# Order of the TensorE waits for gathered expert rows in `add_tokens`

A Trainium2 kernel in raw Bass, reviewed for correctness before it was run.

## The reference

~~~python
import jax, jax.numpy as jnp
from jax import lax
import numpy as np
D_MODEL = 1024
BATCH = 1
SEQ = 512
DEPTH = 2
DEC_BATCH = 1
DEC_SEQ = 32
PAST_LEN = 256
CHUNK = 64
D_MIX = D_MODEL
D_POOL = D_MIX // 4
POOL_WINDOWS = (2, 4, 8, 16)
POOL_GROUP = D_POOL // len(POOL_WINDOWS)
POOL_HIST = max(POOL_WINDOWS) - 1
D_CONF = (D_MIX - D_POOL) // 2
CONF_WIDTH = 31
D_SC = D_MIX - D_POOL - D_CONF
SC_WIDTH = 3
D_IN = D_POOL + 2 * D_CONF + 3 * D_SC
PEER_HEADS = 8
PEER_NKEYS = 128
PEER_EXPERTS = PEER_NKEYS * PEER_NKEYS
PEER_TOPK = 16
PEER_DKEY = 128
PEER_DHALF = PEER_DKEY // 2
PEER_BLOCK = 128
EPS = 1e-6
kernel_name = 'hybrid_pool_conformer_shortconv_peer_step'
def rms_norm(x, g):
    xf = x.astype(jnp.float32)
    y = xf * lax.rsqrt(jnp.mean(xf * xf, axis=-1, keepdims=True) + EPS)
    return (y * g.astype(jnp.float32)).astype(x.dtype)
def layer_norm(x, g, b):
    xf = x.astype(jnp.float32)
    mu = jnp.mean(xf, axis=-1, keepdims=True)
    var = jnp.mean(jnp.square(xf - mu), axis=-1, keepdims=True)
    y = (xf - mu) * lax.rsqrt(var + EPS)
    return (y * g.astype(jnp.float32) + b.astype(jnp.float32)).astype(x.dtype)
def causal_depthwise(z, hist, w):
    width = w.shape[0]
    zp = jnp.concatenate([hist.astype(z.dtype), z], axis=1)
    y = lax.conv_general_dilated(zp, w[:, None, :].astype(z.dtype), window_strides=(1,), padding='VALID',
                                 dimension_numbers=('NWC', 'WIO', 'NWC'), feature_group_count=z.shape[-1])
    return y, zp[:, zp.shape[1] - (width - 1):]
def pool_mixer(u, hist, start, w_pool, scale):
    bsz, L, _ = u.shape
    up = jnp.concatenate([hist.astype(u.dtype), u], axis=1)
    csp = jnp.pad(jnp.cumsum(up.astype(jnp.float32), axis=1), ((0, 0), (1, 0), (0, 0)))
    pos = jnp.arange(L, dtype=jnp.float32) + start
    off = POOL_HIST + 1
    parts = []
    for g, w in enumerate(POOL_WINDOWS):
        sl = slice(g * POOL_GROUP, (g + 1) * POOL_GROUP)
        s = csp[:, off:off + L, sl] - csp[:, off - w:off - w + L, sl]
        cnt = jnp.minimum(pos + 1.0, float(w))
        parts.append(s / cnt[None, :, None])
    mean = jnp.concatenate(parts, axis=-1)
    d = (mean - u.astype(jnp.float32)).astype(u.dtype).reshape(bsz, L, len(POOL_WINDOWS), POOL_GROUP)
    y = jnp.einsum('blgc,gcd->blgd', d, w_pool).reshape(bsz, L, D_POOL) * scale
    return y, up[:, up.shape[1] - POOL_HIST:]
def mixer(h, hist_pool, hist_dw, hist_sc, start, w_in, w_pool, pool_scale, w_dw, b_dw, ln_g, ln_b, w_sc, w_out):
    p = h @ w_in
    cuts = [D_POOL, D_POOL + D_CONF, D_POOL + 2 * D_CONF, D_POOL + 2 * D_CONF + D_SC, D_POOL + 2 * D_CONF + 2 * D_SC]
    u_pool, c_val, c_gate, s_h, s_b, s_c = jnp.split(p, cuts, axis=-1)
    y_a, nh_pool = pool_mixer(u_pool, hist_pool, start, w_pool, pool_scale)
    z = c_val * jax.nn.sigmoid(c_gate)
    zc, nh_dw = causal_depthwise(z, hist_dw, w_dw)
    y_b = jax.nn.silu(layer_norm(zc + b_dw, ln_g, ln_b))
    ys, nh_sc = causal_depthwise(s_c * s_h, hist_sc, w_sc)
    y_c = s_b * ys
    out = jnp.concatenate([y_a, y_b, y_c], axis=-1) @ w_out
    return out, nh_pool, nh_dw, nh_sc
def peer(h, w_q, sub_keys, expert_u, expert_v):
    bsz, L, D = h.shape
    T = bsz * L
    t = h.reshape(T, D)
    q = (t @ w_q).reshape(T, PEER_HEADS, 2, PEER_DHALF)
    s = jnp.einsum('thpd,hpnd->thpn', q, sub_keys)
    ts, ti = lax.top_k(s, PEER_TOPK)
    cand_s = (ts[:, :, 0, :, None] + ts[:, :, 1, None, :]).reshape(T, PEER_HEADS, PEER_TOPK * PEER_TOPK)
    cand_i = (ti[:, :, 0, :, None] * PEER_NKEYS + ti[:, :, 1, None, :]).reshape(T, PEER_HEADS, PEER_TOPK * PEER_TOPK)
    best_s, best_j = lax.top_k(cand_s, PEER_TOPK)
    ids = jnp.take_along_axis(cand_i, best_j, axis=-1)
    gates = jax.nn.softmax(best_s.astype(jnp.float32), axis=-1).astype(h.dtype)
    blk = min(PEER_BLOCK, T)
    nblk = -(-T // blk)
    pad = nblk * blk - T
    tb = jnp.pad(t, ((0, pad), (0, 0))).reshape(nblk, blk, D)
    ib = jnp.pad(ids, ((0, pad), (0, 0), (0, 0))).reshape(nblk, blk, PEER_HEADS, PEER_TOPK)
    gb = jnp.pad(gates, ((0, pad), (0, 0), (0, 0))).reshape(nblk, blk, PEER_HEADS, PEER_TOPK)
    def expert_block(args):
        xb, idb, gtb = args
        act = jax.nn.gelu(jnp.einsum('td,thkd->thk', xb, expert_u[idb]), approximate=False)
        return jnp.einsum('thk,thkd->td', gtb * act, expert_v[idb])
    out = lax.map(expert_block, (tb, ib, gb)).reshape(nblk * blk, D)[:T]
    return out.reshape(bsz, L, D)
def setup_inputs(seed: int = 0) -> dict:
    key = jax.random.key(seed)
    ks = jax.random.split(key, 24)
    def nrm(k, shape, scale):
        return jax.random.normal(k, shape, jnp.float32) * scale
    return {
        'x_prompt': nrm(ks[0], (BATCH, SEQ, D_MODEL), 1.0),
        'x_sample': nrm(ks[1], (DEC_BATCH, DEC_SEQ, D_MODEL), 1.0),
        'state_pool': nrm(ks[2], (DEPTH, DEC_BATCH, POOL_HIST, D_POOL), 1.0),
        'state_dwconv': nrm(ks[3], (DEPTH, DEC_BATCH, CONF_WIDTH - 1, D_CONF), 0.5),
        'state_shortconv': nrm(ks[4], (DEPTH, DEC_BATCH, SC_WIDTH - 1, D_SC), 1.0),
        'g_mix': 1.0 + nrm(ks[5], (DEPTH, D_MODEL), 0.02),
        'w_in': nrm(ks[6], (DEPTH, D_MODEL, D_IN), D_MODEL ** -0.5),
        'w_pool': nrm(ks[7], (DEPTH, len(POOL_WINDOWS), POOL_GROUP, POOL_GROUP), POOL_GROUP ** -0.5),
        'pool_scale': 1.0 + nrm(ks[8], (DEPTH, D_POOL), 0.02),
        'w_dw': nrm(ks[9], (DEPTH, CONF_WIDTH, D_CONF), CONF_WIDTH ** -0.5),
        'b_dw': nrm(ks[10], (DEPTH, D_CONF), 0.02),
        'ln_g': 1.0 + nrm(ks[11], (DEPTH, D_CONF), 0.02),
        'ln_b': nrm(ks[12], (DEPTH, D_CONF), 0.02),
        'w_sc': nrm(ks[13], (DEPTH, SC_WIDTH, D_SC), SC_WIDTH ** -0.5),
        'w_out': nrm(ks[14], (DEPTH, D_MIX, D_MODEL), D_MIX ** -0.5),
        'g_ffn': 1.0 + nrm(ks[15], (DEPTH, D_MODEL), 0.02),
        'w_q': nrm(ks[16], (DEPTH, D_MODEL, PEER_HEADS * PEER_DKEY), D_MODEL ** -0.5),
        'sub_keys': nrm(ks[17], (DEPTH, PEER_HEADS, 2, PEER_NKEYS, PEER_DHALF), PEER_DHALF ** -0.5),
        'expert_u': nrm(ks[18], (DEPTH, PEER_EXPERTS, D_MODEL), D_MODEL ** -0.5),
        'expert_v': nrm(ks[19], (DEPTH, PEER_EXPERTS, D_MODEL), PEER_HEADS ** -0.5),
        'g_final': 1.0 + nrm(ks[20], (D_MODEL,), 0.02),
    }
def reference(x_prompt, x_sample, state_pool, state_dwconv, state_shortconv, g_mix, w_in, w_pool, pool_scale,
              w_dw, b_dw, ln_g, ln_b, w_sc, w_out, g_ffn, w_q, sub_keys, expert_u, expert_v, g_final):
    xp, xs = x_prompt, x_sample
    bp = x_prompt.shape[0]
    zp_pool = jnp.zeros((bp, POOL_HIST, D_POOL), x_prompt.dtype)
    zp_dw = jnp.zeros((bp, CONF_WIDTH - 1, D_CONF), x_prompt.dtype)
    zp_sc = jnp.zeros((bp, SC_WIDTH - 1, D_SC), x_prompt.dtype)
    pool_p, dw_p, sc_p, pool_s, dw_s, sc_s = [], [], [], [], [], []
    for l in range(DEPTH):
        m, a, b, c = mixer(rms_norm(xp, g_mix[l]), zp_pool, zp_dw, zp_sc, 0, w_in[l], w_pool[l], pool_scale[l],
                           w_dw[l], b_dw[l], ln_g[l], ln_b[l], w_sc[l], w_out[l])
        xp = xp + m
        xp = xp + peer(rms_norm(xp, g_ffn[l]), w_q[l], sub_keys[l], expert_u[l], expert_v[l])
        pool_p.append(a); dw_p.append(b); sc_p.append(c)
        m, a, b, c = mixer(rms_norm(xs, g_mix[l]), state_pool[l], state_dwconv[l], state_shortconv[l], PAST_LEN,
                           w_in[l], w_pool[l], pool_scale[l], w_dw[l], b_dw[l], ln_g[l], ln_b[l], w_sc[l], w_out[l])
        xs = xs + m
        xs = xs + peer(rms_norm(xs, g_ffn[l]), w_q[l], sub_keys[l], expert_u[l], expert_v[l])
        pool_s.append(a); dw_s.append(b); sc_s.append(c)
    y_prompt = rms_norm(xp, g_final)
    y_sample = rms_norm(xs, g_final)
    return (y_prompt, y_sample, jnp.stack(pool_p), jnp.stack(dw_p), jnp.stack(sc_p),
            jnp.stack(pool_s), jnp.stack(dw_s), jnp.stack(sc_s))
_drawn_inputs = setup_inputs
def setup_inputs(seed=0):
    import zlib
    import numpy as np
    out = dict(_drawn_inputs(seed))
    spreads = {}
    factors = {'ln_b': 2.804, 'g_final': 2.953}
    for name, (base, spread) in spreads.items():
        noise = np.random.default_rng([zlib.crc32(name.encode()), seed]).standard_normal(out[name].shape)
        drawn = base * np.exp(spread * noise) if base else spread * noise
        out[name] = __import__('jax').numpy.asarray(drawn.astype(out[name].dtype))
    for name, factor in factors.items():
        out[name] = (out[name] * factor).astype(out[name].dtype)
    return out
~~~

## The kernel before

This version passed the check below.

Parts that the change does not touch are left out, as marked.

~~~python
import math
from contextlib import ExitStack
import concourse.bass as bass
from concourse import mybir
ALU = mybir.AluOpType
ACT = mybir.ActivationFunctionType
AX = mybir.AxisListType
F32 = mybir.dt.float32
U32 = mybir.dt.uint32
I32 = mybir.dt.int32
P = 128
RING = 13
GROUP = 8
TICKS = 42
EPS = 1e-6
LOWEST = -3.0e38
NORM, NORM_ROWS, TURN_X, HT_SET, PROJ_A, PROJ_B, GATE_SIGMOID, HISTORY, GLU = 0, 1, 2, 3, 4, 6, 6, 6, 7
CONV, PROJ_C, KEEP_B, POOLING, TURN_B, POOL_MIX, SH_COPY, POOL_KEEP, SHORT, MEAN, CENTRE = 8, 8, 9, 9, 10, 10, 11, 11, 12, 12, 13
OUT_A, OUT_B, SQUARE, VAR, SCALE, SILU, REPEAT, OUT_C, STATES, X1 = 13, 14, 14, 15, 16, 17, 18, 18, 19, 19
STD2, NORM2, TURN_X1, HT2_SET, QUERY, SCORES, ROUTE, FINISH, LOAD_X = 20, 21, 22, 23, 24, 26, 27, 39, 28
TURN_H = 40
CONV_TICKS = 4
QUARTERS = 4
QUARTERED = 2
GELU_AT = ((4, 6, 14, 27), (8, 16, 21, 27))
U_QUARTERS = ([8] * 4 + [16] * 2 + [6, 6, 1, 1, 1, 1, 8, 8] + [2] * 8 + [3, 3, 4, 3, 3],
              [4] * 8 + [2, 2, 2, 2, 8, 8, 4, 4] + [4, 6, 6, 8, 8] + [5, 5, 5, 6, 6, 5])
V_CLOSE = [2, 3, 3, 4, 4, 4] + [4] * 6 + [2] * 3
V_QUARTERS = ([0] * 5 + [32, 0, 2, 5, 5, 5, 5, 1, 1, 0, 2, 2, 1, 1, 1, 1, 2, 2, 2, 3, 3, 2] + V_CLOSE,
              [0] * 9 + [6, 6, 6, 2, 2, 2, 2, 0, 2, 1, 2, 1, 2, 2, 2, 3, 3, 2] + V_CLOSE)
PARKED = 3
ORDER = [(0, 0), (0, 1), (0, 2), (0, 3), (0, 4), (1, 0), (1, 1), (1, 4), (1, 2), (1, 3)]
U_WEIGHT = [0, 5, 5, 6, 7, 7, 7, 7] + [0] * 34
U_LONG = [0, 6, 6, 7, 7, 8, 7, 8, 0, 0, 0, 0, 1, 6, 6] + [5] * 9 + [7, 7] + [0] * 16
V_WEIGHT = [4, 3, 3, 2, 3, 3, 3, 3, 6, 7, 7, 7, 6] + [2] * 11 + [3, 3, 3, 5] + [5] * 11 + [3, 3, 3]
V_ALONE = [2, 2, 2, 2, 3, 3, 3, 3, 7, 8, 7, 7, 5, 2, 3, 2, 3, 2, 4, 2, 2, 2, 2, 2, 6, 6, 2] + [4] * 8 + [2, 0, 4, 4, 2, 2, 2]
V_LATE = [3, 3, 3, 5] + [5] * 10 + [3, 3, 3]
V_CONV = [1] * 8 + [6] * 4 + [0] * 13 + V_LATE
V_SHORT = [0.5] * 8 + [6] * 4 + [0] * 13 + V_LATE
V_LIGHT = [1] * 8 + [4] * 4 + [0.5] * 13 + V_LATE
V_OWN = {0: V_QUARTERS[0], 1: V_QUARTERS[1], 2: V_CONV, 3: V_LIGHT, 4: V_ALONE, 5: V_SHORT, 6: V_LIGHT, 7: V_ALONE, 8: V_SHORT}
U_END = [27, 27, 26, 26, 8, 26, 26, 8, 26, 26]
GELU, WEIGH, TURN = 0, 1, 2
V_PLAN = {0: [(0, 42, 0, 0, 128)], 1: [(0, 42, 1, 0, 96)],
# ... lines 45 to 50 left out
X_PLAN = [("sum", 0, (0, 36), (1, 2)), ("sum", 1, (2, 10), (2, 27)), ("sum", 2, (3, 10), (3, 36)),
# ... lines 52 to 55 left out
SPLIT = 2
SWITCH, SWITCH_W_IN, SWITCH_W_OUT, SWITCH_W_Q = 3, 9, 19, 27
def build(nc, A, O):
    DEPTH, D = A["g_mix"].shape
    SEQ, LS = A["x_prompt"].shape[1], A["x_sample"].shape[1]
    DP, DC, DSC = A["state_pool"].shape[3], A["state_dwconv"].shape[3], A["state_shortconv"].shape[3]
    HP, HC, HS = A["state_pool"].shape[2], A["state_dwconv"].shape[2], A["state_shortconv"].shape[2]
    NE = A["expert_u"].shape[1]
    HEADS, NK, DH = A["sub_keys"].shape[1], A["sub_keys"].shape[3], A["sub_keys"].shape[4]
    TOPK = 16
    KPICK = HEADS * TOPK
    DC8 = D // P
    CP, CC, CS = DP // P, DC // P, DSC // P
    D_IN = DP + 2 * DC + 3 * DSC
    WINDOWS = (2, 4, 8, 16)
    TILES = SEQ // P + 1
    ITEMS = len(ORDER)
    COPIES = P // LS
    SPICK = KPICK // COPIES
    HALVES = 2 * GROUP
# ... lines 76 to 122 left out
    def v_at(n, tick):
        weight = V_OWN.get(n, V_WEIGHT)
        return [("v", v, i) for t0, t1, v, lo, hi in V_PLAN.get(n, ()) for i in share(weight, t0, t1, lo, hi, tick)]
    def merged(some, others):
        both = [((i + 0.5) / len(part), p, key) for p, part in enumerate((some, others)) for i, key in enumerate(part)]
        return [key for _, _, key in sorted(both)]
    def opening():
        first, second = ([key for tick in ticks for key in u_at(0, tick)] for ticks in (range(4), range(4, 6)))
        some = [key for tick in range(6) for key in v_at(0, tick)]
        return first[:-PARKED - 1] + merged(first[-PARKED - 1:], some[:PARKED]) + merged(second, some[PARKED:])
    FETCHES = opening() + [key for n in range(ITEMS + 1) for tick in range(0 if n else 6, TICKS)
                           for key in v_at(n, tick) + u_at(n, tick)]
    AT = {key: i for i, key in enumerate(FETCHES)}
    assert len(AT) == sum(picks(v) + width(v) for v in range(ITEMS))
    def landed(engine, key):
        engine.wait_ge(s_row[AT[key] % RING], 16 * (AT[key] // RING + 1))
    def done(engine, key):
        engine.wait_ge(s_free[AT[key] % RING], AT[key] // RING + 1)
    def last_u(n):
        return "u", n, picks(n) - 1
# ... lines 143 to 155 left out
    GROUPS = [(v, g) for v in range(ITEMS) for g in range(width(v) // GROUP)]
# ... lines 157 to 170 left out
    SUMS = [v for what, v, _, _ in X_PLAN if what != "norm"]
    NORMS = [v for what, v, _, _ in X_PLAN if what != "sum"]
    assert SUMS == list(range(ITEMS))
    TURNED = [v for what, v, _, _ in X_PLAN if what == "sum"]
# ... lines 175 to 194 left out
    with ExitStack() as ctx:
        def sb(name, shape, dt=F32):
            return ctx.enter_context(nc.sbuf_tensor(name, shape, dt))
        def ps(name):
            return ctx.enter_context(nc.psum_tensor(name, [P, 1024], F32))
        def sem(name):
            return ctx.enter_context(nc.semaphore(name))
# ... lines 202 to 236 left out
        x_mid = nc.dram_tensor("x_mid", [SEQ + LS, D], F32).ap()
        keys_1 = nc.dram_tensor("keys_1", [P, HEADS * NK], F32).ap()
        NCH = HC + 1 + 3 + HS + 1
        TAP, BIAS, LNG, LNB, STAP = 0, HC + 1, HC + 2, HC + 3, HC + 4
        TAP_LOADS = ((0, 16), (16, 24), (24, 28), (28, HC + 1))
        FIRST_TAPS = HC + 1 - 8
        PARTS = ((0, 3), (3, 5), (5, 7), (7, 8))
# ... lines 244 to 286 left out
        FIRST_STD = 14
        first_scale = stat[:, FIRST_STD + 1:FIRST_STD + 2]
        TAPS = HC // CONV_TICKS + 1
# ... lines 290 to 293 left out
        STATE_CHUNKS = [(ubuf, c, HP) for c in range(CP)] + [(zbuf, c, HC) for c in range(CC)] + \
# ... lines 295 to 585 left out
        def _(act):
# ... lines 587 to 608 left out
            def mixer(m, tick):
                l = layer(m)
                L = width(m)
# ... lines 612 to 810 left out
        def _(pe):
# ... lines 812 to 848 left out
            def turn_keys(l, dst):
                pe.wait_ge(s_kld, 16 * DEPTH)
                pe.wait_ge(s_gnS, 1)
                pe.wait_ge(s_prmS, 1)
                pe.wait_ge(s_yc, 1)
                for h in range(HEADS):
                    last = turn(dst[:, h * P:(h + 1) * P], rows[:, 2 + l, h * P:(h + 1) * P])
                last.then_inc(s_ktT, 1)
            def project_out(m, c, start, stop):
                pe.wait_ge(s_wout, 16 * (layer(m) + 1))
                for half in (0, 512):
                    last = nc.tensor.matmul((psA if m else psH)[:, half:half + 512], yT[:, c, :], w_out[:, c, half:half + 512],
                                            start=start, stop=stop)
                    if stop and m == 0 and half == 0:
                        last.then_inc(s_mixa, 1)
                if stop:
                    last.then_inc(s_mix, 1)
            def project(m, dst, first, k):
                pe.wait_ge(s_win[k // 2], 16 * (layer(m) + 1))
                for c in range(DC8):
                    o = first + c * P
                    last = nc.tensor.matmul(dst[:, c * P:c * P + width(m)], w_in[:, k, o:o + P], hT[:, k, 0:width(m)],
                                            start=k == 0 and c % 4 == 0, stop=k == DC8 - 1, skip_group_check=True)
                return last
            def mixer(m, tick):
                l = layer(m)
                L = width(m)
                if tick == NORM:
                    if is_sample(m):
                        pe.wait_ge(s_hst, 48 * samples(m))
                        for i, (_, _, n) in enumerate(STATE_CHUNKS):
                            last = turn(psB[:, i * 32:i * 32 + n], upper[0:n, i * P:(i + 1) * P], n)
                        last.then_inc(s_hstT, 1)
                if tick == TURN_X:
                    pe.wait_ge(s_xn, m + 1)
                    for c in range(DC8):
                        last = turn(psA[:, c * P:(c + 1) * P], xn[:, c * P:(c + 1) * P])
                    last.then_inc(s_t1, 1)
                if tick == PROJ_A:
                    pe.wait_ge(s_hT, m + 1)
                    if m == 1:
                        pe.wait_ge(s_sck, 1)
                    if is_sample(m):
                        pe.wait_ge(s_hist, samples(m))
                if tick in (PROJ_A, PROJ_A + 1):
                    for k in range(4 * (tick - PROJ_A), 4 * (tick - PROJ_A) + 4):
                        pe.wait_ge(s_win[k // 2], 16 * (l + 1))
                        for half in (0, 512):
                            last = nc.tensor.matmul(psB[:, half:half + 512], hT[:, k, :], w_in[:, k, half:half + 512],
                                                    start=k == 0, stop=k == DC8 - 1, skip_group_check=True)
                        if k < DC8 - 1:
                            yield
                    if tick == PROJ_A + 1:
                        last.then_inc(s_pAt, 1)
                        yield
                        pe.wait_ge(s_pAc, m)
                        for c in range(DC8):
                            last = turn(psB[:, c * P:(c + 1) * P], upper[:, c * P:(c + 1) * P])
                        last.then_inc(s_pA, 1)
                if m == 1 and tick == PROJ_B:
                    pe.wait_ge(s_idsT, QUARTERS)
                    pe.wait_ge(s_cT, weighed(0, 1))
                if m and tick in (PROJ_B, PROJ_B + 1):
                    for k in range(4 * (tick - PROJ_B), 4 * (tick - PROJ_B) + 4):
                        for half in (0, 512):
                            nc.tensor.matmul(psA[:, half:half + 512], hT[:, k, :], w_in[:, k, D + half:D + half + 512],
                                             start=k == 0, stop=k == DC8 - 1, skip_group_check=True)
                        if k < DC8 - 1:
                            yield
                if tick == PROJ_C:
                    pe.wait_ge(s_z, m + 1)
                    for k in range(DC8):
                        last = nc.tensor.matmul(p_sc2[:, 0, 0:L], w_in[:, k, 2 * D:D_IN], hT[:, k, 0:L],
                                                start=k == 0, stop=k == DC8 - 1)
                    last.then_inc(s_pC, 1)
                if tick == TURN_B and m:
                    pe.wait_ge(s_pBc, m)
                    for c in range(DC8):
                        last = turn(psA[:, c * P:(c + 1) * P], hT[:, c, :])
                    last.then_inc(s_pB, 1)
                    yield
                if tick == POOL_MIX:
                    if m == 2:
                        pe.wait_ge(s_cT, weighed(1, 0))
                    pe.wait_ge(s_wp, 16 * (l + 1) * len(WINDOWS))
                    pe.wait_ge(s_pd, m + 1)
                    for c in range(CP):
                        last = nc.tensor.matmul(p_ya[:, c, 0:L], w_pool[:, c, :], pdif[:, c, 0:L],
                                                start=True, stop=True)
                    last.then_inc(s_ya, 1)
                if tick == MEAN:
                    pe.wait_ge(s_yp, m + 1)
                    pe.wait_ge(s_zc, m + 1)
                    for c in range(CC):
                        last = nc.tensor.matmul(p_mean[:, 0:L], ones[:, :], zc[:, c, 0:L],
                                                start=c == 0, stop=c == CC - 1)
                    last.then_inc(s_mean, 1)
                if tick == OUT_A:
                    pe.wait_ge(s_yc, m + 1)
                    project_out(m, 0, True, False)
                    yield
                    project_out(m, 1, False, False)
                if tick == OUT_B:
                    project_out(m, 5, False, False)
                    yield
                    project_out(m, 6, False, False)
                if tick == VAR:
                    pe.wait_ge(s_sq, m + 1)
                    for c in range(CC):
                        last = nc.tensor.matmul(p_var[:, 0:L], ones[:, :], sig[:, c, 0:L],
                                                start=c == 0, stop=c == CC - 1)
                    last.then_inc(s_var, 1)
                    yield
                    project_out(m, 7, False, False)
                if tick == OUT_C:
                    if outputs_state(m):
                        pe.wait_ge(s_lstd, m + 1)
                        for i, (buf, c, n) in enumerate(STATE_CHUNKS):
                            last = turn(psB[0:n, i * P:(i + 1) * P], buf[:, c, L:L + n])
                        last.then_inc(s_nst, 1)
                        yield
                    pe.wait_ge(s_yb, m + 1)
                    if is_sample(m):
                        pe.wait_ge(s_yr, samples(m))
                    project_out(m, 2, False, False)
                    yield
                    project_out(m, 3, False, False)
                    yield
                    project_out(m, 4, False, True)
                if tick == TURN_X1 and m == 0:
                    pe.wait_ge(s_x1a, 1)
                    for c in range(DC8):
                        if c == 4:
                            last.then_inc(s_t2a, 1)
                            pe.wait_ge(s_x1, 1)
                        last = turn(psB[:, c * P:(c + 1) * P], xb[:, c * P:(c + 1) * P])
                    last.then_inc(s_t2, 1)
                elif tick == TURN_X1:
                    pe.wait_ge(s_xn2, m + 1)
                    if 0 < m <= QUARTERED:
                        pe.wait_ge(s_cT, weighed(m - 1, 2))
                    if outputs_state(m):
                        pe.wait_ge(s_nsc, state_count(m))
                    for c in range(DC8):
                        last = turn(psB[:, c * P:(c + 1) * P], xn[:, c * P:(c + 1) * P])
                    last.then_inc(s_t2, 1)
                if tick in (QUERY, QUERY + 1):
                    if tick == QUERY:
                        pe.wait_ge(s_hT2, m + 1)
                        pe.wait_ge(s_wq, 16 * (l + 1))
                    for k in range(4 * (tick - QUERY), 4 * (tick - QUERY) + 4):
                        for half in (0, 512):
                            last = nc.tensor.matmul(psB[:, half:half + 512], hT[:, k, :], w_q[:, k, half:half + 512],
                                                    start=k == 0, stop=k == DC8 - 1, skip_group_check=True)
                        if k < DC8 - 1:
                            yield
                    if tick == QUERY + 1:
                        last.then_inc(s_qry, 1)
                if tick == SCORES:
                    if l == 0:
                        pe.wait_ge(s_kset, 1)
                    else:
                        pe.wait_ge(s_k1ld, 16)
                    for q in range(2):
                        yield
                        pe.wait_ge(s_qt, turned(m, q))
                        for h in range(4 * q, 4 * q + 4):
                            last = turn(psA[:, h * P:(h + 1) * P], xb[:, h * P:(h + 1) * P])
                        last.then_inc(s_qtT, 1)
                    for q, dst, made in ((0, psB, s_sc), (1, psA, s_sc2)):
                        yield
                        pe.wait_ge(s_qT, copied(m, q))
                        for h in range(4 * q, 4 * q + 4):
                            for half in range(2):
                                r = slice(half * DH, (half + 1) * DH)
                                to, t, o = dst, slice(0, P), 512 * half + NK * (h % 4)
                                if is_sample(m):
                                    to, t, o = psB, slice(h // 2 * LS, (h // 2 + 1) * LS), 512 * half + NK * (h % 2)
                                last = nc.tensor.matmul(to[t, o:o + NK], qT[r, h, t], keys[r, h, :],
                                                        start=True, stop=True)
                        last.then_inc(made, 1)
                if tick == FINISH:
                    pe.wait_ge(s_idf, upto(m))
                    if m < QUARTERED:
                        for part in range(QUARTERS):
                            last = turn_quarter(psA[:, LS * part:LS * (part + 1)], idf[m], part)
                    else:
                        last = turn_tile(m, psA, idf[m])
                    last.then_inc(s_iT, 1)
            def turn_h(n):
                if n:
                    pe.wait_ge(s_cT, weighed(n - 1))
                pe.wait_ge(s_hT2, n + 1)
                for c in range(DC8):
                    last = turn(psH[:, c * P:(c + 1) * P], hT[:, c, :])
                last.then_inc(s_h, 1)
            def turn_coefficients(n):
                pe.wait_ge(s_coef, weighed(n))
                turn_tile(n, psH, coef).then_inc(s_cturn, 1)
            def add_tokens(some):
                for _, v, i in some:
                    at = AT["v", v, i]
                    k = GROUPS.index((v, i // GROUP))
                    if i == 0 and v:
                        pe.wait_ge(s_yend, v)
                    if i == 0 and v == 0:
                        pe.wait_ge(s_idsT, upto(0, 1))
                    if i % GROUP == 0:
                        pe.wait_ge(s_strip, k + 1)
                    landed(pe, ("v", v, i))
                    a, b = place(v, i)
                    first = (k % 2 * GROUP + i % GROUP + 1) * LS - 1 - (QUARTERS * b if v < QUARTERED else b)
                    start, stop = i < 4, i + 4 >= width(v)
                    parts, n = max(2, sections(v)), sections(v)
                    for s in range(parts):
                        g, c, e = (a + 4 // n * s) % 4, D // parts * s, D // parts * (s + 1)
                        last = nc.tensor.matmul(acc[LS * g:LS * (g + 1), c:e], strip[:, first:first + LS],
                                                rows[:, at % RING, c:e], start=start, stop=stop,
                                                skip_group_check=True)
                    last.then_inc(s_free[at % RING], 1)
            def first_projection():
                pe.wait_ge(s_hT, 1)
                def gated(part):
                    pe.wait_ge(s_win[part], 16)
                    for k in range(*PARTS[part]):
                        for c in range(CP, DC8):
                            last = nc.tensor.matmul(psB[:, c * P:(c + 1) * P], w_in[:, k, c * P:(c + 1) * P], hT[:, k, :],
                                                    start=k == 0 and c in (CP, 4), stop=k == DC8 - 1,
                                                    skip_group_check=True)
                    return last
                def pooled(part):
                    for k in range(*PARTS[part]):
                        for c in range(CP):
                            last = nc.tensor.matmul(p_u0[:, c, :], w_in[:, k, c * P:(c + 1) * P], hT[:, k, :],
                                                    start=k == 0 and c == 0, stop=k == DC8 - 1, skip_group_check=True)
                    return last
                gated(0)
                taps()
                pe.wait_ge(s_gnS, 1)
                pooled(0)
                gated(1)
                pooled(1)
                project(0, psA, D, 0)
                gated(2)
                gated(3).then_inc(s_pA, 1)
                pooled(2)
                pooled(3).then_inc(s_u0, 1)
                for k in range(1, DC8):
                    project(0, psA, D, k)
            def first_queries():
                pe.wait_ge(s_hT2a, 1)
                pe.wait_ge(s_wq, 16)
                def queries(pair):
                    for k in range(DC8):
                        if k == 4 and pair == 0:
                            pe.wait_ge(s_hT2, 1)
                        for h in (2 * pair, 2 * pair + 1):
                            last = nc.tensor.matmul(q0[pair][:, h % 2, :], w_q[:, k, h * P:(h + 1) * P], hT[:, k, :],
                                                    start=k == 0 and h % 2 == 0, stop=k == DC8 - 1,
                                                    skip_group_check=True)
                    last.then_inc(s_qry, 1)
                def scores(pair):
                    for h in (2 * pair, 2 * pair + 1):
                        for half in range(2):
                            r = slice(half * DH, (half + 1) * DH)
                            last = nc.tensor.matmul(scores0(pair, h % 2, half), qT0[r, h, :], keys[r, h, :], start=True, stop=True)
                    return last
                queries(0)
                pe.wait_ge(s_kset, 1)
                pe.wait_ge(s_k1, 1)
                pe.wait_ge(s_qT, 1)
                scores(0).then_inc(s_sc, 1)
                queries(1)
                pe.wait_ge(s_qT, 2)
                scores(1).then_inc(s_sc, 1)
                queries(2)
                queries(3)
                pe.wait_ge(s_qT, 4)
                turn_h(0)
                scores(2)
                scores(3).then_inc(s_sc2, 1)
            params()
            pe.wait_ge(s_ones, 1)
            for _ in mixer(0, TURN_X):
                pass
            first_projection()
            for tick in (POOL_MIX, PROJ_C):
                for _ in mixer(0, tick):
                    pass
            pe.wait_ge(s_yp, 1)
            project_out(0, 0, True, False)
            project_out(0, 1, False, False)
            pe.wait_ge(s_yc, 1)
            project_out(0, 5, False, False)
            for _ in mixer(0, MEAN):
                pass
            project_out(0, 6, False, False)
            for _ in mixer(0, VAR):
                pass
            turn_keys(0, acc)
            for tick in (OUT_C, TURN_X1):
                for _ in mixer(0, tick):
                    pass
            turn_keys(1, psA)
            first_queries()
            turn_quarter_ids(0)
            for n in range(ITEMS + 1):
                for tick in range(TICKS):
                    if (n, tick) == (0, 5):
                        turn_quarter_ids(1)
                    if (n, tick) == (0, 6):
                        turn_quarter_ids(2)
                        turn_quarter_ids(3)
                    if (n, tick) == (0, GELU_AT[0][0] + 1):
                        turn_quarter_coefficients(0, 0)
                    for part in weighed_at(n, tick):
                        if part and not (n, tick) == (0, GELU_AT[0][0]):
                            turn_quarter_coefficients(n, part)
                    for v in ended(n, tick, TURN):
                        turn_coefficients(v)
                    if tick == TURN_H and n + 1 < ITEMS:
                        turn_h(n + 1)
                    tokens = v_at(n, tick)
                    some = 8 if (n, tick) == (0, 5) else 4
                    if n + 1 < ITEMS:
                        for _ in mixer(n + 1, tick):
                            if tokens:
                                add_tokens(tokens[:some])
                                tokens = tokens[some:]
                    for i in range(0, len(tokens), some):
                        add_tokens(tokens[i:i + some])
                    if (n, tick) == (1, GELU_AT[1][0]):
                        turn_quarter_coefficients(1, 0)
        @block.vector
        def _(dve):
            steps = [0]
            def step(ins):
                ins.then_inc(dve_step, 1)
                steps[0] += 1
            def settle(back=0):
                if steps[0] > back:
                    dve.wait_ge(dve_step, steps[0] - back)
            def chain(ins):
                step(ins)
                settle()
            def consts():
                nc.vector.memset(eps[:, :], EPS)
                nc.vector.memset(ones[:, :], 1.0)
                nc.vector.memset(strip[:, :], 0.0)
                chain(nc.vector.memset(stat[:, :], 0.0))
                dve.sem_inc(s_ones, 1)
                dve.wait_ge(s_const, 3)
                chain(nc.vector.tensor_copy(iota_f[:, :], iota_i[:, :]))
                for g, w in enumerate(WINDOWS):
                    r = slice(64 * (g % 2), 64 * (g % 2) + 64)
                    step(nc.vector.tensor_scalar(rcnt[r, g // 2, :], iota_f[r, 0:TOPK], 1.0, float(w),
                                                 ALU.add, ALU.min))
                settle()
                chain(nc.vector.reciprocal(rcnt[:, :, :], rcnt[:, :, :]))
            def gains():
                dve.wait_ge(s_gnT, 1)
                nc.vector.tensor_copy(
                    gain[:, :, :],
                    psH[:, 0:DEPTH * 64].rearrange("p (g r) -> p g r", r=64)[:, :, 0:2 * DC8 + CP])\
                    .then_inc(s_gnS, 1)
                dve.wait_ge(s_gnS, 1)
            def channels():
                dve.wait_ge(s_prmT, 1)
                nc.vector.tensor_copy(
                    chan[:, :, :, :].rearrange("p l c r -> p (l c) r"),
                    acc[:, 0:DEPTH * CC * 64].rearrange("p (g r) -> p g r", r=64)[:, :, 0:NCH]).then_inc(s_prmS, 1)
                dve.wait_ge(s_prmS, 1)
            def invert_std(col, n=P):
                return nc.vector.reciprocal(stat[0:n, col + 1:col + 2], stat[0:n, col + 1:col + 2])
            def scale_turned(ps_src, l, first, c=0, e=DC8):
                return nc.vector.tensor_tensor(
                    hT[:, c:e, :], ps_src[:, c * P:e * P].rearrange("p (c t) -> p c t", t=P),
                    gain[:, l, first + c:first + e].unsqueeze(2).to_broadcast([P, e - c, P]), ALU.mult)
            def taps(m, some):
                l, L = layer(m), width(m)
                chunks = CC if m else CC - 1
                for k in some:
                    if k % 3 == 2:
                        yield
                    for c in range(chunks):
                        z = zbuf[:, c, k:k + L]
                        w = chan[:, l, c, k:k + 1]
                        settle(chunks - 1 if k else 0)
                        if k == 0:
                            step(nc.vector.tensor_scalar(p_conv[:, c, 0:L], z, w, chan[:, l, c, BIAS:BIAS + 1],
                                                         ALU.mult, ALU.add))
                        else:
                            to = zc if k == HC else p_conv
                            step(nc.vector.scalar_tensor_tensor(out=to[:, c, 0:L], in0=z, scalar=w,
                                                                in1=p_conv[:, c, 0:L], op0=ALU.mult, op1=ALU.add))
            def histories(m):
                for buf, h in ((zbuf, HC), (ubuf, HP), (mbuf, HS)):
                    if first_tile(m):
                        chain(nc.vector.memset(buf[:, :, 0:h], 0.0))
                    elif not is_sample(m):
                        chain(nc.vector.tensor_copy(buf[:, :, 0:h], buf[:, :, P:P + h]))
                yield
            def pool_windows(m):
                L = width(m)
                E = HP + L
                chain(nc.vector.tensor_tensor(win_a[:, :, 1:E], ubuf[:, :, 1:E], ubuf[:, :, 0:E - 1], ALU.add))
                chain(nc.vector.tensor_tensor(win_b[:, :, 3:E], win_a[:, :, 3:E], win_a[:, :, 1:E - 2], ALU.add))
                chain(nc.vector.tensor_tensor(win_a[:, 1, 7:E], win_b[:, 1, 7:E], win_b[:, 1, 3:E - 4], ALU.add))
                chain(nc.vector.tensor_tensor(win_b[64:128, 1, 15:E], win_a[64:128, 1, 15:E],
                                              win_a[64:128, 1, 7:E - 8], ALU.add))
# ... lines 1259 to 1279 left out
            def short_conv(m):
# ... lines 1281 to 1305 left out
                dve.sem_inc(s_yc, 1)
            def top16(some):
                back = len(some) - 1
                n = 512 // len(some)
                rest = [left[:, i * n:i * n + values.shape[-1]] for i, (values, _, _) in enumerate(some)]
                for values, out_v, _ in some:
                    step(nc.vector.max(out_v[:, 0:8], values))
                for values, out_v, out_i in some:
                    settle(back)
                    step(nc.vector.max_index(out_i[:, 0:8], out_v[:, 0:8], values))
                yield
                for (values, out_v, _), r in zip(some, rest):
                    step(nc.vector.match_replace(r, out_v[:, 0:8], values, LOWEST))
                yield
                for (_, out_v, _), r in zip(some, rest):
                    settle(back)
                    step(nc.vector.max(out_v[:, 8:16], r))
                for (_, out_v, out_i), r in zip(some, rest):
                    settle(back)
                    step(nc.vector.max_index(out_i[:, 8:16], out_v[:, 8:16], r))
                settle()
            def top_keys(m, pair):
                q = pair // 2
                src = psA if q else psB
                some = [(h, half) for h in range(2) for half in range(2)]
                if m == 0 and pair < 2:
                    dve.wait_ge(s_sc, pair + 1)
# ... lines 1333 to 1337 left out
                yield from top16([(src[:, o:o + NK] if m else scores0(pair, h, half, True), tv[:, h, half, :], ti[:, h, half, :])
                                  for h, half in some for o in (512 * half + NK * (2 * (pair % 2) + h),)])
                chain(nc.vector.tensor_copy(tif[:, :, :, :], ti[:, :, :, :]))
            def top_sums(m, pair):
# ... lines 1342 to 1546 left out
            def take_row(n, r):
                j = AT["u", n, r] % RING
                if r == 0:
                    dve.wait_ge(s_h, n + 1)
                landed(dve, ("u", n, r))
                nc.vector.tensor_tensor_reduce(rows[:, j, :], rows[:, j, :], psH[:, :], 1.0, 0.0,
                                               ALU.mult, ALU.add, dots[:, r:r + 1]).then_inc(s_free[j], 1)
# ... lines 1554 to 1612 left out
_INS = ['x_prompt', 'x_sample', 'state_pool', 'state_dwconv', 'state_shortconv', 'g_mix', 'w_in', 'w_pool',
        'pool_scale', 'w_dw', 'b_dw', 'ln_g', 'ln_b', 'w_sc', 'w_out', 'g_ffn', 'w_q', 'sub_keys', 'expert_u',
        'expert_v', 'g_final']
_OUTS = ['y_prompt', 'y_sample', 'new_pool_prompt', 'new_dwconv_prompt', 'new_shortconv_prompt',
         'new_pool_sample', 'new_dwconv_sample', 'new_shortconv_sample']
def kernel(**inputs):
# ... lines 1619 to 1624 left out
    for name in _INS:
        a = _np.ascontiguousarray(inputs[name])
        arrays[f"in_{name}"] = a
        ins[name] = nc.dram_tensor(f"in_{name}", a.shape, _mybir.dt.from_np(a.dtype), kind="ExternalInput").ap()
# ... lines 1629 to 1634 left out
    for name, s in zip(_OUTS, out_shapes):
        outs[name] = nc.dram_tensor(f"out_{name}", tuple(s), _mybir.dt.float32, kind="ExternalOutput").ap()
# ... lines 1637 to 1640 left out
~~~

## The change

`add_tokens` accumulates a batch of gathered `expert_v` rows into `acc`, and each row arrives by DMA in one slot of a 13-slot ring. The change takes the arrival wait out of the per-row loop and places all waits of the batch at its head, latest row first. Once the last row is there, the earlier waits should pass at once, so the matmuls of the batch can issue back to back. The matmuls, their flags and the slot releases stay as they were.

~~~diff
--- before.py
+++ after.py
@@ -1045,8 +1045,10 @@
             def turn_coefficients(n):
                 pe.wait_ge(s_coef, weighed(n))
                 turn_tile(n, psH, coef).then_inc(s_cturn, 1)
             def add_tokens(some):
+                for key in reversed(some):
+                    landed(pe, key)
                 for _, v, i in some:
                     at = AT["v", v, i]
                     k = GROUPS.index((v, i // GROUP))
                     if i == 0 and v:
@@ -1054,9 +1056,8 @@
                     if i == 0 and v == 0:
                         pe.wait_ge(s_idsT, upto(0, 1))
                     if i % GROUP == 0:
                         pe.wait_ge(s_strip, k + 1)
-                    landed(pe, ("v", v, i))
                     a, b = place(v, i)
                     first = (k % 2 * GROUP + i % GROUP + 1) * LS - 1 - (QUARTERS * b if v < QUARTERED else b)
                     start, stop = i < 4, i + 4 >= width(v)
                     parts, n = max(2, sections(v)), sections(v)
~~~

## The check

The check is the build for the chip, then a run in the instruction-level simulator with its race detector on. The run must end, and the outputs must be finite and agree with the reference within bounds. The ways it can end:

A. it passes
B. a data race: two accesses to the same memory (SBUF, PSUM or DRAM) that nothing orders, a PSUM bank conflict among them
C. a semaphore race: a wait that different increments can meet, or an increment or clear that is not ordered with a wait and can change what the wait sees
D. deadlock or hang: instructions wait on each other for ever, whether the build finds the cycle, the simulator stops, or the run times out
E. NaN or inf turns up in an output or on the way
F. wrong values: finite, but they differ from the reference by more than the check allows
G. a read of memory that was never written or still holds another tile's data, or an access out of bounds
H. the build refuses the kernel: no space, an operand or instruction that the hardware rules do not allow, or a check of the builder such as low-precision accumulation
I. the chip stops the program with an error

## The review, before the run

**What changes.** TensorE used to wait for row i, run its matmuls and release the slot with `last.then_inc(s_free[at % RING], 1)`, then wait for row i+1. Now every row of `some` must have landed before any row of `some` is released. That is safe only if no row of a batch needs a slot held by another row of the same batch. With `RING = 13`, the positions `AT[key]` within one batch must span fewer than 13.

**Ordinary ticks.** From tick 6 of item 0 onward, `FETCHES` is built from `v_at(n, tick) + u_at(n, tick)`. The v rows of a tick are therefore contiguous and a batch is four rows, so the span is 3. This is safe.

**The opening, the place of least trust.** At `(0, 5)` the batch is eight, from `some = 8 if (n, tick) == (0, 5) else 4`. The v rows there are not contiguous, because `opening()` interleaves them with u rows.
- `U_QUARTERS[0]` begins `[8] * 4 + [16] * 2`, so `first` is u0..u31 and `second` is u32..u63.
- `V_QUARTERS[0]` is zero for five ticks and then 32, and its weights sum to 128. Tick 5 therefore holds v0..v31.
- `first[:-PARKED - 1]` puts u0..u27 at positions 0..27.
- Merging u28..u31 with v0..v2 gives u28=28, v0=29, u29=30, v1=31, u30=32, v2=33, u31=34.
- Merging 32 u rows with 29 v rows alternates at its start: u32=35, v3=36, u33=37, v4=38, u34=39, v5=40, u35=41, v6=42, u36=43, v7=44.

The first batch is v0..v7, at positions 29 to 44, a span of 15. Two pairs share a slot: v0 and v6 (29 and 42, slot 3), and v1 and v7 (31 and 44, slot 5).

**Semaphore counts.** The first new wait is `landed(pe, v7)`, which is `s_row[5] >= 16 * (44 // 13 + 1) = 64`. Positions 5, 18 and 31 have brought it to 48. The fourth gather into slot 5 may start only when v1 has been consumed, the `done` condition `s_free[5] >= 31 // 13 + 1 = 3`. DVE released u5 and u18, so the count is 2. The third increment is on v1's matmul, which now sits behind the wait for v7 in TensorE's program order.

The gather of v6 has the same cycle with v0 on slot 3. An in-order fetcher would stop there first, at position 42. The fetch code is not shown, but it must hold this wait. Without it the earlier kernel would overwrite rows still being read.

**Nothing else breaks the cycle.** `mixer(1, 5)` yields after its first projection step, and `add_tokens(tokens[:8])` runs on TensorE there. No other engine increments `s_free` for a v row. DVE then runs out of u rows, since u36 at position 43 lies behind the stalled gather. The old code passed because v0 and v1 were released before v6 and v7 were awaited.

**Checked and found safe.**
- Reversing the waits is harmless in itself, since each slot has its own semaphore and the thresholds are unchanged.
- `s_strip`, `s_yend` and `s_idsT` are still waited on before the matmuls that need them.
- `start`, `stop`, strip offsets, `acc` ranges and the s_free increment counts are untouched, so no new numerical or PSUM hazard appears.
- Every matmul still follows the arrival of its own row, so no stale or unwritten row is read.
- No operand or allocation changes, so the build has nothing new to refuse.

Chances: A 3%, B 1%, C 1%, D 93%, E 0.5%, F 0.5%, G 0.5%, H 0.25%, I 0.25%.

Forecast: D.

## The result

The version deadlocked.

~~~text
DeadlockException: Deadlock detected!
simulate(): machine quiescent with 20 timeline(s) still parked — deadlock:
  core 0 I-10690: parked on SemWait { wait: SyncWait { sync_type: semaphore, id: 193, ant_name: Some("row_landed_5"), wait_mode: sem_ge_imm, wait_value: Some(64), wait_reg: None }, receive_overhead_ns: 12 }
  core 0 I-16371: parked on SemWait { wait: SyncWait { sync_type: semaphore, id: 192, ant_name: Some("row_landed_4"), wait_mode: sem_ge_imm, wait_value: Some(64), wait_reg: None }, receive_overhead_ns: 7 }
  core 0 I-16373: parked on DeviceAcquire { device: Engine { engine: DVE, component: WAIT_STAGE }, role: OTHER, parts: DeviceParts { mask: 65535, mode: 0 } }
  core 0 I-16375: parked on DeviceAcquire { device: Engine { engine: DVE, component: WAIT_STAGE }, role: OTHER, parts: DeviceParts { mask: 65535, mode: 0 } }
  core 0 I-16377: parked on DeviceAcquire { device: Engine { engine: DVE, component: WAIT_STAGE }, role: OTHER, parts: DeviceParts { mask: 65535, mode: 0 } }
  core 0 I-16379: parked on DeviceAcquire { device: Engine { engine: DVE, component: WAIT_STAGE }, role: OTHER, parts: DeviceParts { mask: 65535, mode: 0 } }
  core 0 I-16381: parked on DeviceAcquire { device: Engine { engine: DVE, component: WAIT_STAGE }, role: OTHER, parts: DeviceParts { mask: 65535, mode: 0 } }
  core 0 I-16383: parked on DeviceAcquire { device: Engine { engine: DVE, component: WAIT_STAGE }, role: OTHER, parts: DeviceParts { mask: 65535, mode: 0 } }
  core 0 I-16385: parked on DeviceAcquire { device: Engine { engine: DVE, component: WAIT_STAGE }, role: OTHER, parts: DeviceParts { mask: 65535, mode: 0 } }
  core 0 I-16387: parked on DeviceAcquire { device: Engine { engine: DVE, component: WAIT_STAGE }, role: OTHER, parts: DeviceParts { mask: 65535, mode: 0 } }
  core 0 I-511: parked on SemWait { wait: SyncWait { sync_type: semaphore, id: 204, ant_name: Some("row_done_3"), wait_mode: sem_ge_imm, wait_value: Some(3), wait_reg: None }, receive_overhead_ns: 8 }
  core 0 I-81: parked on SemWait { wait: SyncWait { sync_type: semaphore, id: 166, ant_name: Some("x_mixed"), wait_mode: sem_ge_imm, wait_value: Some(2), wait_reg: None }, receive_overhead_ns: 0 }
  core 0 I-9235: parked on SemWait { wait: SyncWait { sync_type: semaphore, id: 206, ant_name: Some("row_done_5"), wait_mode: sem_ge_imm, wait_value: Some(4), wait_reg: None }, receive_overhead_ns: 8 }
  core 0 I-9236: parked on DeviceAcquire { device: Engine { engine: Activation, component: WAIT_STAGE }, role: OTHER, parts: DeviceParts
~~~

## The repair

A later version passed the same check. Against the failing version:

~~~diff
--- before.py
+++ after.py
@@ -1040,29 +1040,32 @@
                     pe.wait_ge(s_cT, weighed(n - 1))
                 pe.wait_ge(s_hT2, n + 1)
                 for c in range(DC8):
                     last = turn(psH[:, c * P:(c + 1) * P], hT[:, c, :])
                 last.then_inc(s_h, 1)
             def turn_coefficients(n):
                 pe.wait_ge(s_coef, weighed(n))
                 turn_tile(n, psH, coef).then_inc(s_cturn, 1)
             def add_tokens(some):
-                for key in reversed(some):
-                    landed(pe, key)
+                for _, v, i in reversed(some):
+                    if v:
+                        landed(pe, ("v", v, i))
                 for _, v, i in some:
                     at = AT["v", v, i]
                     k = GROUPS.index((v, i // GROUP))
                     if i == 0 and v:
                         pe.wait_ge(s_yend, v)
                     if i == 0 and v == 0:
                         pe.wait_ge(s_idsT, upto(0, 1))
                     if i % GROUP == 0:
                         pe.wait_ge(s_strip, k + 1)
+                    if v == 0:
+                        landed(pe, ("v", v, i))
                     a, b = place(v, i)
                     first = (k % 2 * GROUP + i % GROUP + 1) * LS - 1 - (QUARTERS * b if v < QUARTERED else b)
                     start, stop = i < 4, i + 4 >= width(v)
                     parts, n = max(2, sections(v)), sections(v)
                     for s in range(parts):
                         g, c, e = (a + 4 // n * s) % 4, D // parts * s, D // parts * (s + 1)
                         last = nc.tensor.matmul(acc[LS * g:LS * (g + 1), c:e], strip[:, first:first + LS],
                                                 rows[:, at % RING, c:e], start=start, stop=stop,
                                                 skip_group_check=True)
~~~

## Which parts matter

Each of these was run through the same check:

- only the part of the repair at lines 1049 to 1050 (from `for key in reversed(some):`) of the failing version: failed with a data race ("RaceCondition: Single-core race (core 0) / READ(rows) without proper synchronization with prior op WRITE(rows) that updates row_landed_12 to 48, but this READ only waited on row_landed_12 >= 32. The prior op is SDMA packets on SWDGE queue 0 (qPoolDynamic) engines 0,1,2,3,4,5,6,7,8,9,10,11,12,13,14,15 (#38 on engine 0). / Prior Instruction I-496 :  PL DMACopy out=[dt.float32@rows_set+12288:[[13312, 128], [1, 1024]]] in=[dt.float32@in_expert_v_set:[[1024, 32768], [1, 1024]], dt.uint32@idsT_set+1:[[256, 128], [1, 1]], R[Pool_last_index_494]] queue=qPoolDyna")
- only the part of the repair at lines 1060 to 1060 (from `a, b = place(v, i)`) of the failing version: deadlocked, as before

## Why

**The fault.** The change waits for all rows of a batch before any row of that batch is released:

`for key in reversed(some):`
`landed(pe, key)`

The releases, `last.then_inc(s_free[at % RING], 1)`, come later in TensorE's program order. This is safe only while no two rows of one batch share a slot of the ring, and `RING = 13`. At `(0, 5)` the batch is eight, by `some = 8 if (n, tick) == (0, 5) else 4`, and `opening()` has interleaved those v rows with u rows.

**Positions.**
- The first merge gives u28=28, v0=29, u29=30, v1=31, u30=32, v2=33, u31=34.
- The second starts u32=35, v3=36, u33=37, v4=38, u34=39, v5=40, u35=41, v6=42, u36=43, v7=44.

The batch v0..v7 runs from position 29 to position 44, a span of 15. v0 and v6 share slot 3 (29 and 42), and v1 and v7 share slot 5 (31 and 44).

**Code order and the cycle.**
- On TensorE the waits for v7, v6, ... v0 come first, and v0's matmuls with their release of slot 3 come after them.
- On the fetching side the gather at position 42 comes before those at 43 and 44.
- TensorE stands at the wait for v7: slot 5, 16 * (44 // 13 + 1) = 64. The tool prints `row_landed_5` with `wait_value: Some(64)`.
- v7's gather lies behind v6's, which needs v0's slot back: 29 // 13 + 1 = 3. The tool prints `row_done_3` with `wait_value: Some(3)`.
- That third increment sits on v0's last matmul, behind TensorE's wait. The cycle is closed.

Two other lines fit as consequences. `row_landed_4` at 64 is position 43, u36, which DVE needs next; the DVE entries in `WAIT_STAGE` are consistent with a queue behind it. `row_done_5` at 4 is the release of v7, 44 // 13 + 1 = 4.

**The repair.** It has two halves, and the runs show that both are needed.
- The `if v:` guard at the head takes item 0's rows out of the early waits. This removes the cycle.
- `if v == 0: landed(pe, ("v", v, i))` inside the loop gives those rows back their arrival wait, in the old place.

The second half alone still deadlocked, because the head waits remained. The first half alone raced on `rows`: the prior write raises `row_landed_12` to 48, which is slot 12, position 38, v4, and the read had waited only for 32.

Together they cure the fault: v0 is again released before v6 is awaited. Items above 0 keep the early waits. From tick 6 of item 0 on, the v rows of a tick are contiguous in `FETCHES` and come in batches of at most four, so the span of a batch is at most 3. `reversed` has no part in the fault. In forward order the wait for v6 would still precede v0's release (not run).

The guard also covers item 0's later ticks, which the arithmetic does not require. Batches of four at `(0, 5)` would fit the ring by the same count (not run).

**Not settled.** The fetch loop, `share` and `u_at` are left out. That the gathers are issued in `FETCHES` order is inferred from the printed thresholds. The message names no engine for the `row_landed_5`, `row_done_3` or `row_done_5` waiters, it is cut off, and the `x_mixed` waiter is not explained. Why the half repair's race is first reported at v4 is not shown either.

## On a chip

The chip would hang as well: TensorE waits for a gather that cannot start until a later TensorE matmul has released its slot, so no timing resolves it. This rests on the code's semaphore counts and on the Trainium skill page "Debugging Trainium Hangs", which names an unsatisfiable set of semaphore waits as a cause of hangs. No chip run is shown.

## The review in hindsight

The review was right in both letter and cause. The deciding step was to turn the change into a condition, that positions within one batch must "span fewer than 13", and then to test it where batches are not contiguous. Writing out `opening()` gave v0..v7 at 29 to 44 and the two shared slots.

Its numbers match the message: `s_row[5]` at 64 for TensorE, the stop at position 42 for slot 3 (`row_done_3` at 3), and DVE short of u36 at position 43 (`row_landed_4` at 64). It also said openly that the fetch code is not shown and why that code must hold the slot wait.

It did not foresee the waiter on `row_done_5` at 4, the release of v7, but that waiter is a consequence and lies outside the cycle. No step in the argument needs correcting.

## What to carry to other kernels

When arrival waits are hoisted to the head of a batch, every fetch issued up to the batch's last row, other consumers' rows included, must be able to start without a release made inside the batch. Count the span of the batch in fetch order, other consumers' rows included, and compare it with the ring's depth. Check the prologue and any special batch size separately, since four contiguous rows fit here while eight interleaved ones did not. If a hoisted wait is withdrawn for some rows, put their wait back at the use: the half repair without it raced.
